# A change to a kernel

A Trainium2 kernel in raw Bass. Each change is traced through the code before it is run; then its result is given, and at the end why.

## The inputs

From the reference program:

~~~python
D_MODEL = 1024
BATCH = 1
SEQ = 256
DEPTH = 1
D_MIX = D_MODEL
CONV_WIDTH = D_MIX // 2
CONV_GROUPS = 8
CONV_K = 3
GLA_WIDTH = D_MIX - CONV_WIDTH
GLA_HEADS = 4
GLA_DV = GLA_WIDTH // GLA_HEADS
GLA_DK = GLA_DV // 2
GLA_RANK = 16
GLA_NORMALIZER = 16.0
GLA_CHUNK = 64
N_EXPERTS = 32
TOP_K = 4
D_FF = D_MODEL
SWIGLU_LIMIT = 7.0
SWIGLU_ALPHA = 1.702
MOE_BLOCK = 256
RMS_EPS = 1e-5
D_IN = 3 * CONV_WIDTH + 2 * GLA_HEADS * GLA_DK + 2 * GLA_WIDTH + GLA_RANK
kernel_name = "hybrid_conv_gla_moe_block"
_drawn_inputs = setup_inputs
def setup_inputs(seed: int = 0) -> dict:
    key = jax.random.key(seed)
    ks = jax.random.split(key, 17)
    f32 = jnp.float32
    def nrm(k, shape, scale):
        return jax.random.normal(k, shape, f32) * scale
    return {
        "x": nrm(ks[0], (BATCH, SEQ, D_MODEL), 1.0),
        "norm_mix_g": 1.0 + nrm(ks[1], (DEPTH, D_MODEL), 0.02),
        "w_in": nrm(ks[2], (DEPTH, D_MODEL, D_IN), D_MODEL ** -0.5),
        "conv_w": nrm(ks[3], (DEPTH, CONV_K, CONV_WIDTH), CONV_K ** -0.5),
        "w_gk_up": nrm(ks[4], (DEPTH, GLA_RANK, GLA_HEADS * GLA_DK), GLA_RANK ** -0.5),
        "b_gk_up": nrm(ks[5], (DEPTH, GLA_HEADS * GLA_DK), 0.1),
        "gla_norm_g": 1.0 + nrm(ks[6], (DEPTH, GLA_DV), 0.02),
        "w_out": nrm(ks[7], (DEPTH, D_MIX, D_MODEL), D_MIX ** -0.5),
        "norm_ffn_g": 1.0 + nrm(ks[8], (DEPTH, D_MODEL), 0.02),
        "w_router": nrm(ks[9], (DEPTH, D_MODEL, N_EXPERTS), D_MODEL ** -0.5),
        "b_router": nrm(ks[10], (DEPTH, N_EXPERTS), 0.01),
        "w_gate_up": nrm(ks[11], (DEPTH, N_EXPERTS, D_MODEL, 2 * D_FF), D_MODEL ** -0.5),
        "b_gate_up": nrm(ks[12], (DEPTH, N_EXPERTS, 2 * D_FF), 0.02),
        "w_down": nrm(ks[13], (DEPTH, N_EXPERTS, D_FF, D_MODEL), D_FF ** -0.5),
        "b_down": nrm(ks[14], (DEPTH, N_EXPERTS, D_MODEL), 0.02),
        "norm_final_g": 1.0 + nrm(ks[15], (D_MODEL,), 0.02),
    }
def setup_inputs(seed=0):
    import zlib
    import numpy as np
    out = dict(_drawn_inputs(seed))
    spreads = {}
    factors = {'gla_norm_g': 3.248,
     'b_router': 2.917,
     'b_gate_up': 6.225,
     'b_down': 7.204,
     'norm_final_g': 2.868}
    for name, (base, spread) in spreads.items():
        noise = np.random.default_rng([zlib.crc32(name.encode()), seed]).standard_normal(out[name].shape)
        drawn = base * np.exp(spread * noise) if base else spread * noise
        out[name] = jnp.asarray(drawn.astype(out[name].dtype))
    for name, factor in factors.items():
        out[name] = (out[name] * factor).astype(out[name].dtype)
    return out
~~~

## The kernel

This version passes the check below. Parts that the changes do not touch are left out, as marked.

~~~python
import numpy as np
import concourse.bass as bass
from concourse import mybir
from contextlib import ExitStack
P = 128
D = 1024
T = 256
TT = T // P
KT = D // P
CONV = 512
CT = CONV // P
TAPS = 3
HEADS = 4
DK = 64
DV = 128
PAIRS = HEADS // 2
CH = 64
NCH = T // CH
RANK = 16
QUAD = 32
# ... lines 21 to 28 left out
BLOCKS = T // SLOTS
EXTRA = T * TOP // SLOTS
# ... lines 31 to 33 left out
COL_BGK, COL_GLA, COL_CONV, COL_FFN = 0, 2, 3, 3 + TAPS * CT
# ... lines 35 to 108 left out
def build(nc, x, x_cols, cols_in, w_qk, w_in, w_gk_down, w_gk_up, w_out, w_router, b_router, w_expert, b_gate_up, w_down_last, b_down, norm_final_g, out):
# ... lines 110 to 119 left out
    with ctx:
        def sem(name):
            return ctx.enter_context(nc.semaphore(name))
        def at(name, shape, offset, dt=f32):
# ... lines 124 to 138 left out
        y_t = at("y_t", [P, KT, T], 8192)
# ... lines 140 to 145 left out
        (p_t, bdn, gates_t, bias_t, ident, ones, before, slot1, gates, rank1, chosen, table,
         cols, ss, ss3, rest, root, var, lnv, rstd, tmp2, eps_c, one_c, n_items, cnt, more, block_c, boff_c, exp_c, place, extra1,
         hot, n_f, lmax, four, ngt, ssh, minus_half) = row((
             ("p_t", [P, T], f32), ("bdn", [P, HALF], f32), ("gates_t", [P, TT, P], f32),
             ("bias_t", [P, 2, F // P, E], f32), ("ident", [P, P], f32),
             ("ones", [P, P], f32), ("before", [P, P], f32), ("slot1", [P, P], f32), ("gates", [P, TT, E], f32),
# ... lines 152 to 154 left out
             ("eps_c", [P, 1], f32), ("one_c", [P, 1], f32), ("n_items", [1, 2], i32), ("cnt", [E, 1], f32),
# ... lines 156 to 166 left out
        gk, la, lb, e_neg, e_rem, k_rem, reset, wgk, gkl = row((
            ("gk", [P, PAIRS, T], f32), ("la", [P, PAIRS, T], f32), ("lb", [P, PAIRS, T], f32),
            ("e_neg", [P, PAIRS, T], f32), ("e_rem", [P, PAIRS, T], f32), ("k_rem", [P, PAIRS, T], f32),
            ("reset", [P, PAIRS * NCH, CH], f32), ("wgk", [P, KT, QUAD], f32), ("gkl", [P, T], f32)),
            slot_at(6), slot_end(6))
        qk, k_dec, q_dec, e_pos, k_row, wgu = row((
            ("qk", [P, 2, PAIRS, T], f32), ("k_dec", [P, PAIRS, 2, T], f32), ("q_dec", [P, PAIRS, T], f32),
            ("e_pos", [P, PAIRS, T], f32), ("k_row", [P, TT, PAIRS * P], f32), ("wgu", [P, PAIRS, P], f32)),
            slot_at(7), slot_end(7))
        h_sums = at("h_sums", [P, 4, 4, P], slot_at(6))
        parts_of = at("parts_of", [P, PARTS, 2, P], slot_at(6) + 8192)
        w_sum = at("w_sum", [P, 4, 2 * P], slot_at(6) + 12288)
        v_row, state, sc = row((
            ("v_row", [P, TT, HEADS * DV], f32), ("state", [P, NCH - 1, PAIRS, 2, DV], f32),
            ("sc", [P, TT, HEADS, P], f32)), slot_at(8), slot_end(8))
        g_t, sil, conv, u_t = row((
            ("g_t", [P, HEADS, T], f32), ("sil", [P, HEADS, T], f32), ("conv", [P, CT, T], f32),
# ... lines 184 to 189 stand in the diff
            ("g_h", [P, GPAD + KT * T], f32), ("u_pad", [P, CT, T + TAPS - 1], f32), ("wr", [P, KT, E], f32),
            ("wr_g", [P, KT, E], f32), ("bc", [P, T], f32), ("parts_sb", [P, P], f32),
            ("ident4", [P, E], f32)), slot_at(10), slot_end(10))
        y_sums = at("y_sums", [P, 2, 4, P], slot_at(10) + 4 * (GPAD + KT * T))
        g_mix = g_h[:, 0:KT]
        h_t = g_h[:, GPAD:GPAD + KT * T].rearrange("p (k t) -> p k t", k=KT)
        y_out = at("y_out", [P, TT, D], slot_at(SPARE[0]))
        g_bc = at("g_bc", [P, D], slot_at(SPARE[0]) + 8192)
        slot1x = at("slot1x", [P, BLOCKS, P], slot_at(SPARE[0]) + 12288)
        act_last = at("act_last", [P, F // P, SLOTS], slot_at(SPARE[0]) + 14336)
        x_t_last = at("x_t_last", [P, KT, SLOTS], slot_at(SPARE[1]))
        p_t_last = at("p_t_last", [P, T], slot_at(SPARE[1]) + 2048)
        def act_of(it):
# ... lines 203 to 207 left out
        bank = [ctx.enter_context(nc.psum_tensor(f"bank{i}", [P, 512], f32)) for i in range(4)]
# ... lines 209 to 231 left out
        s_ol = sem("o_log_ready")
# ... lines 233 to 250 left out
        s_gk = sem("gk_ready")
        s_gkb = sem("gk_biased")
        s_ln = sem("softplus_ready")
        s_cs = sem("log_sums_ready")
        s_ex = sem("decays_ready")
        s_dec = sem("decayed_ready")
        s_kt = sem("k_transposed")
        s_krow = sem("k_row_ready")
        s_kv = sem("kv_ready")
        s_st = sem("state_ready")
        s_sc = sem("scores_ready")
        s_sck = sem("scores_kept")
        s_mask = sem("scores_masked")
        s_o = sem("o_ready")
# ... lines 265 to 270 stand in the diff
        s_ys = sem("y_sum_ready")
        s_wsum = sem("out_weight_sum_ready")
        s_xo = sem("out_product_added")
        s_op = sem("out_projected")
        s_x2 = sem("x2_ready")
        s_parts = sem("partial_logits_ready")
        s_partk = sem("partial_logits_kept")
        s_id4 = sem("stacked_identity_ready")
        s_lg = sem("logits_ready")
        s_lgk = sem("logits_less_max")
        s_le = sem("logits_exp")
        s_cho = sem("chosen_ready")
        s_rk = sem("ranked")
        s_cnt = sem("counted")
# ... lines 285 to 317 left out
        s_yl = sem("last_half_added")
        s_gb = sem("g_final_broadcast")
        s_gbk = sem("g_final_ready")
        s_xg2 = sem("x3_times_g")
        s_sq = sem("x3_squared")
        s_xgx = sem("x3_times_g_again")
        s_sqx = sem("x3_squared_again")
        s_tot = sem("x3_mean_square_ready")
        s_pow = sem("x3_rstd_ready")
        s_fin = sem("out_ready_dve")
        s_fin1 = sem("out_ready_act")
        s_slot1x = sem("slot_table_ready")
        s_out = sem("out_stored")
        s_dve = sem("dve_step")
        s_pool = sem("pool_step")
        PROJ = [(QK, 0), (QK, 1), ("gk", 0), (VV, 0), (VV, 1)]
        OUT_BANK = (1, 2, 7)
        TURN_BANK = ((0, 3), (5, 6))
        def two_tiles(n):
            return bank[n % 4][:, :].rearrange("p (a t) -> p a t", a=2)
        def chunk_view(c, k):
            return ring[mix_slot(c)][:, :].rearrange("p (k n) -> p k n", k=k)
        def w_block(c, m, half):
            return chunk_view(BLOCKED[c], KT)[:, 4 * half:4 * half + 4, 2 * P * m:2 * P * (m + 1)]
        def h_block(half, t):
            return h_t[:, 4 * half:4 * half + 4, t * P:(t + 1) * P]
        def out_block(m, half):
            k = slice(0, CT) if half else slice(CT, KT)
            return ring[mix_slot(WO)][:, :].rearrange("p (q k c) -> p q k c", q=2, k=KT)[:, m, k, :]
        def y_block(half, t):
            k = slice(0, CT) if half else slice(CT, KT)
            return y_t[:, k, t * P:(t + 1) * P]
        def quad_of(x, m, t):
            return x[:, 2 * m:2 * m + 2, t * P:(t + 1) * P]
# ... lines 352 to 357 left out
        def _(sp):
            for i, (k0, k1) in enumerate(FIRST_KS):
                c = slice(GPAD + k0 * T if i else 0, GPAD + k1 * T)
# ... lines 361 to 366 left out
            for c in range(1, MIX_CHUNKS):
# ... lines 368 to 372 left out
                if c == VV:
                    h = slice(0, CHUNK // 2)
                    sp.dma_start(ring[mix_slot(VV)][:, h], src[:, h]).then_inc(s_v0, 16)
                    h = slice(CHUNK // 2, CHUNK)
# ... lines 377 to 379 left out
            def load(it, j, e, c=slice(0, CHUNK)):
                at_c = slice(j % 2 * CHUNK + c.start, j % 2 * CHUNK + c.stop)
# ... lines 382 to 393 left out
                                             s_slot[signal_slot(InLoop(first, odd), 2 * i)], 16)
            for g in [0, 1, 2, 6, 7, 3, 4, 5] + list(range(8, len(LOAD_ORDER))):
                it, j = LOAD_ORDER[g]
                if it in PAIRED:
                    if g == LOOP_FROM * ITEM_CHUNKS:
                        load_loop()
                    continue
                if g > 0:
                    if g < 5:
                        sp.wait_ge(s_prod, PRODUCTS * g)
                    elif g == 5:
                        sp.wait_ge(s_quad, QUADS * len(BLOCKED))
                    elif g == 6:
                        sp.wait_ge(s_o, 2)
                    elif g == 7:
                        sp.wait_ge(s_o, 2)
                    elif g == 8:
                        sp.wait_ge(s_ygla, 2)
                        sp.wait_ge(s_quad, QUADS * len(BLOCKED))
                    elif g == 9:
                        sp.wait_ge(s_prod, PRODUCTS * (len(BLOCKED) + 1))
                    elif g == 10:
                        sp.wait_ge(s_op, 2)
                    elif g == 11:
                        sp.wait_ge(s_lg, 2)
                    elif g not in IN_PARTS:
                        sp.wait_ge(s_used, g - RING + 1)
                    if g in IN_PARTS:
                        parts = IN_PARTS[g]
                        for p in range(parts):
                            if g == 10:
                                if p == 1:
                                    sp.wait_ge(s_op, 3)
                            elif p == parts - 1:
# ... lines 428 to 432 left out
                            load(it, j, it, slice(p * CHUNK // parts, (p + 1) * CHUNK // parts))
                    elif (it, j) in PIECES:
                        ends = PIECES[it, j]
                        for p in range(len(ends) - 1):
                            c = slice(ends[p], ends[p + 1])
                            at_c = slice(j % 2 * CHUNK + ends[p], j % 2 * CHUNK + ends[p + 1])
# ... lines 439 to 463 left out
        def _(pool):
            steps = [0]
            def link(ins):
                steps[0] += 1
                ins.then_inc(s_pool, 1)
                pool.wait_ge(s_pool, steps[0])
            pool.memset(ones[:, :], 1.0).then_inc(s_ones, 1)
# ... lines 471 to 474 left out
            link(pool.memset(eps_c[:, :], EPS))
# ... lines 476 to 482 left out
            link(pool.affine_select(out=before[:, :], in_=ones[:, :], compare_op=ALU.is_gt, fill=0.0,
# ... lines 484 to 498 left out
            for t in range(TT):
                pool.affine_select(out=sc[:, t, :, :], in_=sc[:, t, :, :], compare_op=ALU.is_ge, fill=0.0,
                                   base=0, pattern=[[0, HEADS], [1, P]], channel_multiplier=-1).then_inc(s_mask, 1)
# ... lines 502 to 505 left out
            for t in range(TT):
                c = slice(t, t + 1)
# ... lines 508 to 510 left out
        def _(act_e):
            act_e.preload_act_table_set("natural_log_exp_and_others")
            for i, (k0, k1) in enumerate(FIRST_KS):
                c = slice(k0 * HALF, k1 * HALF)
# ... lines 515 to 521 left out
            def rsqrt(t, total, plus):
                roots[0] += 1
                c = slice(t, t + 1)
                act_e.activation(lnv[:, c], total, ACT.Ln, scale=1.0 / D, bias=plus).then_inc(s_lv, 1)
                act_e.wait_ge(s_lv, roots[0])
                act_e.activation(root[:, c], lnv[:, c], ACT.Exp, scale=-0.5).then_inc(s_rs, 1)
# ... lines 528 to 530 left out
            square_sum(1, y_t[:, 0:4, :].rearrange("p k t -> p (k t)"))
            for t in range(TT):
                act_e.wait_ge(s_ss, t + 1)
                rsqrt(t, ss[:, t:t + 1], eps_c[:, 0:1])
# ... lines 535 to 537 left out
            for i in range(SPLITS):
                c = slice(i % 2 * HALF, (i % 2 + 1) * HALF)
                act_e.dma_start(bdn[i * E:(i + 1) * E, :], b_down[0][:, c]).then_inc(s_bias, 16)
            def keep_v(n):
                i = PROJ[n][1]
                act_e.wait_ge(s_pj, n + 1)
                act_e.activation(v_row[:, i, :], bank[n % 4][:, :], ACT.Copy, scale=rstd[:, i:i + 1]).then_inc(s_pk, 1)
# ... lines 545 to 547 left out
            act_e.activation(lb[:, :, :], la[:, :, :], ACT.Exp, scale=-1.0).then_inc(s_sp, 1)
            act_e.wait_ge(s_sp, 2)
            act_e.activation(la[:, :, :], lb[:, :, :], ACT.Ln, bias=one_c[:, 0:1]).then_inc(s_ln, 1)
            keep_v(3)
            act_e.wait_ge(s_cs, 1)
            act_e.activation(e_pos[:, :, :], lb[:, :, :], ACT.Exp, scale=1.0 / NORMALIZER).then_inc(s_ex, 1)
            act_e.activation(e_neg[:, :, :], lb[:, :, :], ACT.Exp, scale=-1.0 / NORMALIZER).then_inc(s_ex, 1)
            act_e.activation(e_rem[:, :, :], gk[:, :, :], ACT.Exp, scale=1.0 / NORMALIZER).then_inc(s_ex, 1)
# ... lines 556 to 559 left out
            def keep_parts(c):
                act_e.wait_ge(s_quad, QUADS * c)
                keep_part(c, 0, 1, acc_a)
                keep_part(c, 1, 3, acc_c)
                keep_part(c, 2, 4, acc_d)
                keep_part(c, 3, 5, acc_a)
            keep_parts(0)
            act_e.preload_act_table_set("sigmoid_and_others")
            act_e.wait_ge(s_quad, QUADS)
            act_e.activation(sil[:, :, :], g_t[:, :, :], ACT.Sigmoid).then_inc(s_sg, 1)
            act_e.preload_act_table_set("natural_log_exp_and_others")
            keep_parts(1)
            for i in range(2):
                act_e.wait_ge(s_o, i + 1)
# ... lines 574 to 586 stand in the diff
                c0 = k0 % 4 * P
                act_e.copy(h_t[:, k0:k1, t * P:(t + 1) * P],
                           dst_bank[:, c0:c0 + (k1 - k0) * P].rearrange("p (a t) -> p a t", t=P)).then_inc(s_trA, 1)
            def square_part(i, c0, c1, junk):
                act_e.activation(junk, xs[:, 1, c0:c1], ACT.Square, accum_out=ss3[:, i:i + 1]).then_inc(s_ss, 1)
            keep_x2(0, 0, 0, 4, bank[0])
            keep_x2(1, 1, 0, 4, bank[5])
            act_e.wait_ge(s_xo, 9)
            square_part(0, 0, 512, h_t[:, 4:8, P:T])
            act_e.wait_ge(s_x2, 1)
            square_sum(0, out_sum[:, :, :].rearrange("p k n -> p (k n)"))
            act_e.wait_ge(s_ss, TT + 2)
            rsqrt(0, ss[:, 0:1], eps_c[:, 0:1])
            keep_x2(2, 0, 4, 8, bank[3])
# ... lines 601 to 611 left out
            act_e.activation(ex[:, :, :], ex[:, :, :], ACT.Exp).then_inc(s_le, 1)
# ... lines 613 to 619 left out
            def keep_p_t(it):
                act_e.wait_ge(s_pt, it + 1)
                act_e.copy(p_t_of(it)[:, :], bank[3][:, 0:T]).then_inc(s_ptk, 1)
# ... lines 623 to 625 left out
            def sigmoid(it, h):
                act_e.wait_ge(s_gl, it * 2 + (h + 1))
                act_e.activation(act_of(it)[:, 4 * h:4 * h + 4, :], gu_b[:, 0, :, :], ACT.Sigmoid, scale=ALPHA).then_inc(s_sig, 1)
# ... lines 629 to 656 left out
            def squares(h, t, done, junk):
                c = slice(h * QUARTER, (h + 1) * QUARTER)
# ... lines 659 to 694 left out
            def scale(t, c0, c1):
                act_e.activation(y_out[:, t, c0:c1], y_out[:, t, c0:c1], ACT.Copy, scale=rstd[:, t:t + 1]).then_inc(s_fin1, 1)
            act_e.wait_ge(s_xg2, 3)
            act_e.wait_ge(s_pow, 1)
            scale(0, 0, HALF)
            act_e.wait_ge(s_pow, 2)
            scale(1, 0, QUARTER)
            scale(1, HALF, HALF + QUARTER)
        @block.vector
        def _(dve):
            steps = [0]
            def link(ins):
                steps[0] += 1
                ins.then_inc(s_dve, 1)
                dve.wait_ge(s_dve, steps[0])
            made = [0]
            def rstd_of(t, total, plus):
                c = slice(t, t + 1)
                dve.tensor_scalar(var[:, c], total, -0.5 / D, plus, ALU.mult, ALU.add).then_inc(s_rstd, 1)
                dve.wait_ge(s_rs, made[0] // 3 + 1)
                dve.wait_ge(s_rstd, made[0] + 1)
                dve.scalar_tensor_tensor(out=tmp2[:, c], in0=root[:, c], scalar=root[:, c], in1=var[:, c],
                                         op0=ALU.mult, op1=ALU.mult).then_inc(s_rstd, 1)
                dve.wait_ge(s_rstd, made[0] + 2)
                dve.scalar_tensor_tensor(out=rstd[:, c], in0=tmp2[:, c], scalar=1.5, in1=root[:, c],
                                         op0=ALU.add, op1=ALU.mult).then_inc(s_rstd, 1)
                dve.wait_ge(s_rstd, made[0] + 3)
                made[0] += 3
            for i, (k0, k1) in enumerate(FIRST_KS):
                dve.wait_ge(s_xc[i], 16)
                for k in range(k0, k1):
                    dve.tensor_scalar(h_t[:, k, :], h_t[:, k, :], g_mix[:, k:k + 1], None, ALU.mult).then_inc(s_h, 1)
            dve.wait_ge(s_cols, 16)
            dve.wait_ge(s_const, 1)
            for t in range(TT):
                dve.wait_ge(s_ss, t + 1)
                rstd_of(t, ss[:, t:t + 1], -0.5 * EPS)
                dve.tensor_scalar(diag[:, t, :], ident[:, :], rstd[:, t:t + 1], None, ALU.mult).then_inc(s_diag, 1)
            dve.wait_ge(s_bc, 1)
            dve.tensor_copy(bc[:, :], bank[7][:, 0:T]).then_inc(s_bck, 1)
            dve.wait_ge(s_bck, 1)
            def twice(row):
                return row[:, :].rearrange("p (a t) -> p a t", a=1).broadcast_to([P, 2, T])
            def keep_scaled(n):
                what, i = PROJ[n]
                dve.wait_ge(s_pj, n + 1)
                if what == "gk":
                    dve.tensor_tensor(gkl[:, :], bank[n % 4][:, 0:T], bc[:, :], ALU.mult).then_inc(s_pkd, 1)
                    return
                dve.tensor_tensor(qk[:, i, :, :], two_tiles(n), twice(bc), ALU.mult).then_inc(s_pkd, 1)
            def scale_h(t):
                dve.wait_ge(s_pj, PROJ.index((VV, t)) + 1)
                c = slice(t * P, (t + 1) * P)
                dve.tensor_tensor(h_t[:, :, c], h_t[:, :, c], bc[:, c].rearrange("p (k t) -> p k t", k=1).broadcast_to([P, KT, P]),
                                  ALU.mult).then_inc(s_hs, 1)
# ... lines 750 to 756 left out
            def sum_2(c):
                dve.wait_ge(s_sum, SUMS * c + 1)
                dve.wait_ge(s_prod, PRODUCTS * c + 1)
                dve.tensor_tensor(w_block(c, 0, 0), w_sum[:, :, :], w_block(c, 0, 0), ALU.subtract).then_inc(s_sum, 1)
            def sum_4(c):
                dve.wait_ge(s_sum, SUMS * c + 3)
                dve.wait_ge(s_prod, PRODUCTS * c + 2)
                dve.tensor_tensor(w_block(c, 0, 1), w_block(c, 0, 1), w_block(c, 0, 0), ALU.subtract).then_inc(s_sum, 1)
            def quadrant(c, m, t, product, src, part):
                dst = quad_of((g_t, u_t, u_pad[:, :, TAPS - 1:], y_t)[c], m, t)
                dve.wait_ge(s_prod, PRODUCTS * c + product)
                ins = dve.tensor_tensor(dst, src, parts_of[:, part, :, :], ALU.add)
                if BLOCKED[c] in (CC, BB):
                    link(ins)
                    ins = dve.tensor_tensor(dst, dst, quad_of(u_t if BLOCKED[c] == CC else conv, m, t), ALU.mult)
# ... lines 772 to 788 left out
            for a in range(PAIRS):
                ins = dve.tensor_scalar(gk[:, a, :], bank[4][:, a * T:(a + 1) * T], cols[:, a:a + 1], None, ALU.add)
# ... lines 791 to 796 left out
            link(dve.tensor_tensor_scan(out=lb[:, :, :].rearrange("p a t -> p (a t)"),
                                        data0=reset[:, :, :].rearrange("p a t -> p (a t)"),
                                        data1=la[:, :, :].rearrange("p a t -> p (a t)"),
                                        initial=0.0, op0=ALU.mult, op1=ALU.add))
# ... lines 801 to 806 left out
            dve.scalar_tensor_tensor(out=q_dec[:, :, :], in0=qk[:, 0, :, :], scalar=DK ** -0.5, in1=e_pos[:, :, :],
                                     op0=ALU.mult, op1=ALU.mult).then_inc(s_dec, 1)
            dve.wait_ge(s_ex, 2)
            dve.tensor_tensor(k_dec[:, :, 0, :], qk[:, 1, :, :], e_neg[:, :, :], ALU.mult).then_inc(s_dec, 1)
            dve.wait_ge(s_ex, 3)
            dve.tensor_tensor(k_rem[:, :, :], qk[:, 1, :, :], e_rem[:, :, :], ALU.mult).then_inc(s_dec, 1)
# ... lines 813 to 819 left out
            sum_2(0)
# ... lines 821 to 824 left out
            sum_4(0)
# ... lines 826 to 833 left out
            def keep_scores(b):
                dve.wait_ge(s_sc, b + 1)
                src = bank[5 + b][:, :].rearrange("p (a t c) -> p t a c", a=PAIRS, t=TT)
                for c in range(2):
                    r = slice(CH * c, CH * (c + 1))
                    dve.tensor_copy(sc[r, :, b:HEADS:2, r], src[r, :, :, r]).then_inc(s_sck, 1)
            for n in range(NCH - 1):
                dve.wait_ge(s_kv, n + 1)
                kv = bank[(6, 7, 4)[n]][:, :].rearrange("p (a b v) -> p a b v", a=PAIRS, b=2)
                for b in range(2):
                    r = slice(DK * b, DK * (b + 1))
                    if n == 0:
                        ins = dve.tensor_copy(state[r, 0, :, b, :], kv[r, :, b, :])
                    else:
                        for a in range(PAIRS):
                            last = (n + 1) * CH - 1
                            ins = dve.scalar_tensor_tensor(out=state[r, n, a, b, :], in0=state[r, n - 1, a, b, :],
                                                           scalar=e_pos[r, a, last:last + 1], in1=kv[r, a, b, :],
                                                           op0=ALU.mult, op1=ALU.add)
# ... lines 853 to 856 left out
            sum_2(1)
            sum_4(1)
# ... lines 859 to 862 left out
            dve.scalar_tensor_tensor(out=sil[:, :, :], in0=sil[:, :, :], scalar=cols[:, COL_GLA:COL_GLA + 1], in1=g_t[:, :, :],
                                     op0=ALU.mult, op1=ALU.mult).then_inc(s_sil, 1)
# ... lines 865 to 868 left out
            def convolve(i):
                for j in range(TAPS):
                    for c in range(2 * i, 2 * i + 2):
                        w = cols[:, COL_CONV + j * CT + c:COL_CONV + j * CT + c + 1]
                        src = u_pad[:, c, j:j + T]
                        if j == 0:
                            ins = dve.tensor_scalar(conv[:, c, :], src, w, None, ALU.mult)
                        else:
                            ins = dve.scalar_tensor_tensor(out=conv[:, c, :], in0=src, scalar=w, in1=conv[:, c, :],
                                                           op0=ALU.mult, op1=ALU.add)
                    link(ins)
            dve.wait_ge(s_late, 16 * 2)
            dve.tensor_tensor(wr_g[:, :, :], wr[:, :, :],
                              cols[:, COL_FFN:COL_FFN + KT].rearrange("p (k a) -> p k a", a=1).broadcast_to([P, KT, E]),
                              ALU.mult).then_inc(s_wr, 1)
            dve.tensor_reduce(ident4[:, :], ident[:, :].rearrange("p (c e) -> p e c", c=SPLITS), AX.X, ALU.add).then_inc(s_id4, 1)
            dve.wait_ge(s_slot[mix_slot(WO)], 16)
            dve.tensor_tensor(out_sum[:, :, :], out_block(1, 0), out_block(1, 1), ALU.add).then_inc(s_wsum, 1)
            dve.tensor_tensor(out_block(1, 0), out_block(0, 0), out_block(1, 0), ALU.subtract).then_inc(s_wsum, 1)
            sum_2(2)
            sum_4(2)
            dve.wait_ge(s_quad, 2 * QUADS)
            quad_11(2)
            sum_1(3)
            sum_3(3)
            quad_22(2)
            quad_21(2)
            dve.wait_ge(s_quad, 2 * QUADS + 3)
            convolve(1)
            quad_12(2)
            dve.wait_ge(s_quad, 2 * QUADS + 4)
            convolve(0)
            sum_2(3)
            sum_4(3)
# ... lines 903 to 913 stand in the diff
            quad_22(3)
            quad_21(3)
            quad_12(3)
            LAST_BLOCK = PRODUCTS * len(BLOCKED)
            dve.wait_ge(s_quad, QUADS * len(BLOCKED))
            dve.tensor_tensor(h_block(0, 1), y_block(1, 1), y_block(0, 1), ALU.subtract).then_inc(s_ys, 1)
            dve.wait_ge(s_ys, 1)
            dve.tensor_tensor(y_sums[:, 1, :, :], y_block(1, 1), y_sums[:, 0, :, :], ALU.subtract).then_inc(s_ys, 1)
            dve.wait_ge(s_ys, 3)
            dve.wait_ge(s_prod, LAST_BLOCK)
            dve.tensor_tensor(h_block(1, 1), y_block(1, 0), y_sums[:, 1, :, :], ALU.subtract).then_inc(s_ys, 1)
            def add_product(m, t, src):
                c = slice(2 * P * m, 2 * P * (m + 1))
                dve.tensor_tensor(xs[:, t, c], xs[:, t, c], src, ALU.add).then_inc(s_xo, 1)
            dve.wait_ge(s_prod, LAST_BLOCK + 1)
# ... lines 929 to 955 left out
            def choose(t):
                link(dve.scalar_tensor_tensor(out=lg[:, t, :], in0=bank[4][:, t * E:(t + 1) * E], scalar=rstd[:, t:t + 1],
                                              in1=br_bc[:, :], op0=ALU.mult, op1=ALU.add))
# ... lines 959 to 962 left out
            def rank_and_place(t):
                dve.wait_ge(s_rk, t + 1)
                link(dve.scalar_tensor_tensor(out=rank1[:, t, :], in0=bank[5][:, t * E:(t + 1) * E], scalar=1.0,
                                              in1=chosen[:, t, :], op0=ALU.add, op1=ALU.mult))
                dve.tensor_scalar(p_row[:, t, :], slot1[:, 0:SLOTS], rank1[:, t, 0:1], rstd[:, t:t + 1],
                                  ALU.is_equal, ALU.mult).then_inc(s_p0, 1)
# ... lines 969 to 979 left out
            link(dve.tensor_scalar(rest[:, 0:1], rest[:, 1:2], 1.0 / D, EPS, ALU.mult, ALU.add))
            dve.tensor_scalar(rest[:, 1:2], rest[:, 0:1], -0.5, None, ALU.mult).then_inc(s_rest, 1)
# ... lines 982 to 984 left out
            dve.tensor_copy(h_t[:, 6:8, P:T], bank[6][:, 2 * P:4 * P].rearrange("p (a t) -> p a t", a=2)).then_inc(s_trD, 1)
# ... lines 986 to 993 left out
            link(dve.tensor_tensor(ex[:, :, :], ex[:, :, :], chosen[:, :, :], ALU.mult))
            link(dve.tensor_reduce(ngt[:, :], ex[:, :, :], AX.X, ALU.add))
            link(dve.reciprocal(ngt[:, :], ngt[:, :]))
            dve.tensor_tensor(gates[:, :, :], ex[:, :, :],
                              ngt[:, :].rearrange("p (t a) -> p t a", a=1).broadcast_to([P, TT, E]), ALU.mult).then_inc(s_gtk, 1)
            dve.wait_ge(s_gtk, 1)
            def place_rows(e, slots):
                for t in range(TT):
                    dve.tensor_scalar(p_row[:, t, :], slots, rank1[:, t, ds(e, 1)], rstd[:, t:t + 1],
                                      ALU.is_equal, ALU.mult)
            def place_gates(e, slots2):
                for t in range(TT):
                    ins = dve.tensor_scalar(p_gate[:, t, :], slots2, rank1[:, t, ds(e, 1)],
                                            gates[:, t, ds(e, 1)], ALU.is_equal, ALU.mult)
                ins.then_inc(s_p, 1)
            def keep_turned(it):
                dve.wait_ge(s_xT, it + 1)
                g = cols[:, COL_FFN:COL_FFN + KT].rearrange("p (a f s) -> p a f s", a=2, s=1)
                dve.tensor_tensor(x_t_of(it)[:, :, :].rearrange("p (a f) s -> p a f s", a=2),
                                  bank[3][:, :].rearrange("p (f a s) -> p a f s", f=4, a=2),
                                  g.broadcast_to([P, 2, 4, SLOTS]), ALU.mult).then_inc(s_xt, 1)
            dve.tensor_copy(gates4[:, :, :, :], gates[:, :, :].rearrange("p t (a e) -> p t a e", a=1)
                            .broadcast_to([P, TT, SPLITS, E])).then_inc(s_gtk, 1)
            for i in range(2):
                dve.wait_ge((s_xT_a, s_xT)[i], 1)
                f = slice(2 * i, 2 * i + 2)
                dve.tensor_tensor(x_t[:, :, :].rearrange("p (a f) s -> p a f s", a=2)[:, :, f, :],
                                  bank[(2, 4)[i]][:, 0:256].rearrange("p (f a s) -> p a f s", f=2, a=2),
                                  cols[:, COL_FFN:COL_FFN + KT].rearrange("p (a f s) -> p a f s", a=2, s=1)[:, :, f, :]
                                  .broadcast_to([P, 2, 2, SLOTS]), ALU.mult).then_inc((s_xt_a, s_xt)[i], 1)
            place_gates(0, slot1[:, :])
            dve.wait_ge(s_gt, 1)
            dve.tensor_copy(gates_t[:, :, :], bank[6][:, 0:T].rearrange("e (t p) -> e t p", t=TT)).then_inc(s_gtk, 1)
# ... lines 1027 to 1030 left out
            def place_extras():
# ... lines 1032 to 1039 left out
                link(dve.scalar_tensor_tensor(out=place[:, :], in0=place[:, :], scalar=1.0, in1=more[:, :],
                                              op0=ALU.add, op1=ALU.mult))
# ... lines 1042 to 1049 left out
            def activate_half(it, e, h):
# ... lines 1051 to 1062 left out
                dve.scalar_tensor_tensor(out=gu_b[:, 1, :, :], in0=gu_b[:, 1, :, :], scalar=1.0,
                                         in1=gu_b[:, 0, :, :], op0=ALU.add, op1=ALU.mult).then_inc(s_um, 1)
                dve.wait_ge(s_sig, it * 2 + (h + 1))
                dve.wait_ge(s_um, it * 2 + (h + 1))
                dve.tensor_tensor(act_of(it)[:, 4 * h:4 * h + 4, :], act_of(it)[:, 4 * h:4 * h + 4, :], gu_b[:, 1, :, :],
                                  ALU.mult).then_inc(s_av, 1)
# ... lines 1069 to 1092 left out
            def times_g(h, t, done):
                def part(x):
                    return x.rearrange("p (a n) -> p a n", a=2)[:, :, h * QUARTER:(h + 1) * QUARTER]
                dve.tensor_tensor(part(y_out[:, t, :]), y2[t][:, :, h * QUARTER:(h + 1) * QUARTER], part(g_bc[:, :]),
                                  ALU.mult).then_inc(done, 1)
# ... lines 1098 to 1126 left out
            link(dve.tensor_scalar(tmp2[:, :], ssh[:, 0, :], 1.0 / D, EPS, ALU.mult, ALU.add))
            def mean_square(t):
                c = slice(t, t + 1)
                dve.wait_ge(s_sq, 3 + t)
                dve.tensor_scalar(var[:, c], ssh[:, 1, c], 1.0 / D, tmp2[:, c], ALU.mult, ALU.add).then_inc(s_tot, 1)
# ... lines 1132 to 1136 left out
            dve.tensor_scalar(y_out[:, 0, HALF:D], y_out[:, 0, HALF:D], rstd[:, 0:1], None, ALU.mult).then_inc(s_fin, 1)
            dve.wait_ge(s_pow, 2)
            for nn in range(2):
                c0 = nn * HALF + QUARTER
                dve.scalar_tensor_tensor(out=y_out[:, 1, c0:c0 + QUARTER], in0=y2[1][:, nn, QUARTER:HALF], scalar=rstd[:, 1:2],
                                         in1=g_bc[:, c0:c0 + QUARTER], op0=ALU.mult, op1=ALU.mult).then_inc(s_fin, 1)
        @block.tensor
        def _(pe):
            mm = nc.tensor.matmul
            pe.wait_ge(s_ones, 1)
            for _ in range(8):
                mm(bank[7][:, 0:P], ones[:, :], ones[:, :], start=True, stop=True)
            pe.wait_ge(s_const, 1)
            def project_gk():
                pe.wait_ge(s_small, 16 * 2)
                for r in range(KT * QUAD // P):
                    for c in range(P // QUAD):
                        k = r * (P // QUAD) + c
                        ins = mm(bank[2][c * QUAD:(c + 1) * QUAD, 0:T], wgk[:, k, :], h_t[:, k, :],
                                 start=r == 0, stop=r == KT * QUAD // P - 1)
                ins.then_inc(s_pj, 1)
            def project_v(t, ks):
                w = chunk_view(VV, KT)
                for k in ks:
# ... lines 1161 to 1166 left out
                    ins = mm(bank[(3, 0)[t]][:, :], h_t[:, k, t * P:(t + 1) * P], w[:, k, :], start=k == 0, stop=k == KT - 1)
                if KT - 1 in ks:
                    ins.then_inc(s_pj, 1)
            def multiply(acc, w, h, first, last):
                for m in range(2):
                    for k in range(4):
                        ins = mm(acc[:, m, :], w[:, k, m * P:(m + 1) * P], h[:, k, :],
                                 start=first and m == 0 and k == 0, stop=last and k == 3, skip_group_check=True)
                ins.then_inc(s_prod, 1)
            def project_blocked(c):
                quads, parts, sums = QUADS * c, PARTS * c, SUMS * c
                pe.wait_ge(s_slot[mix_slot(BLOCKED[c])], 16)
                if c == 0:
                    pe.wait_ge(s_pkd, 3)
                    pe.wait_ge(s_hs, 1)
                else:
                    pe.wait_ge(s_part, parts)
# ... lines 1184 to 1189 stand in the diff
                    pe.wait_ge(s_ts, 1)
                else:
                    pe.wait_ge(s_quad, quads)
                multiply(acc_c, w_sum, h_sums[:, 0, :, :], True, False)
                pe.wait_ge(s_sum, sums + 2)
                if c == 0:
                    pe.wait_ge(s_pk, 2)
                    pe.wait_ge(s_ts, 2)
                multiply(acc_d, w_block(c, 1, 0), h_sums[:, 1, :, :], True, False)
                pe.wait_ge(s_sum, sums + 3)
                pe.wait_ge(s_part, parts + 1)
                if c == 0:
                    pe.wait_ge(s_ts, 3)
                multiply(acc_a, w_block(c, 0, 0), h_sums[:, 2, :, :], False, True)
                pe.wait_ge(s_part, parts + 3)
                if c == 0:
                    pe.wait_ge(s_ts, 4)
                multiply(acc_d, w_block(c, 1, 1), h_sums[:, 3, :, :], False, True)
                pe.wait_ge(s_sum, sums + 4)
                if c == 1:
# ... lines 1210 to 1213 left out
            def project_qk(ms, ks):
                w = chunk_view(QK, KT)
                for k in ks:
                    pe.wait_ge(s_h, k + 1)
                    for m in ms:
                        ins = mm(bank[m // 2][:, m % 2 * T:(m % 2 + 1) * T], w[:, k, m * P:(m + 1) * P], h_t[:, k, :],
# ... lines 1220 to 1230 left out
            for t in range(TT):
                ins = mm(bank[7][:, t * P:(t + 1) * P], ones[:, :], diag[:, t, :], start=True, stop=True)
# ... lines 1233 to 1235 left out
            for a in range(PAIRS):
                ins = mm(bank[4][:, a * T:(a + 1) * T], wgu[:, a, :], gkl[:, :], start=True, stop=True)
# ... lines 1238 to 1248 left out
            def outer(n, a):
                r = slice(CH * (n % 2), CH * (n % 2 + 1))
                for b in range(2):
                    h = 2 * a + b
                    ins = mm(bank[(6, 7, 4)[n]][DK * b:DK * (b + 1), h * DV:(h + 1) * DV],
                             k_row[r, n // 2, a * P + b * DK:a * P + (b + 1) * DK],
                             v_row[r, n // 2, h * DV:(h + 1) * DV], start=True, stop=True)
# ... lines 1256 to 1262 left out
            for b in range(2):
                if b == 1:
                    pe.wait_ge(s_st, 1)
                r = slice(DK * b, DK * (b + 1))
                for a in range(PAIRS):
                    for t in range(TT):
                        for c in range(2):
                            c0 = (a * TT + t) * P + c * CH
                            tokens = slice(t * P + c * CH, t * P + (c + 1) * CH)
                            ins = mm(bank[5 + b][c * CH:(c + 1) * CH, c0:c0 + CH], k_dec[r, a, 0, tokens],
# ... lines 1273 to 1276 left out
            for b in range(2):
                for a in range(PAIRS):
                    for t in range(TT):
                        h = 2 * a + b
                        c0 = a * T + t * P
                        mm(bank[(7, 4)[b]][:, c0:c0 + P], v_row[:, t, h * DV:(h + 1) * DV], sc[:, t, h, :],
                           start=a == 0 and t == 0, stop=False, skip_group_check=True)
            for a in range(PAIRS):
                for n in range(1, NCH):
                    for b in range(2):
                        r = slice(DK * b, DK * (b + 1))
                        c0 = a * T + n * CH
                        ins = mm(bank[(7, 4)[b]][:, c0:c0 + CH], state[r, n - 1, a, b, :], q_dec[r, a, n * CH:(n + 1) * CH],
                                 start=False, stop=a == 1 and n == NCH - 1, skip_group_check=True)
# ... lines 1291 to 1300 stand in the diff
                for _ in range(n):
                    mm(bank[1][:, 0:P], ones[:, :], before[:, :], start=True, stop=True)
            def multiply_rows(acc, y, w, first, last):
                for k in range(CT):
                    ins = mm(acc, y[:, k, :], w[:, k, :], start=first and k == 0, stop=last and k == CT - 1, skip_group_check=True)
                ins.then_inc(s_prod, 1)
            def out_project_blocked():
                multiply_rows(out_a, y_block(0, 0), out_block(0, 0), True, False)
                pe.wait_ge(s_wsum, 1)
                pe.wait_ge(s_ys, 1)
                multiply_rows(out_c, y_sums[:, 0, :, :], out_sum, True, False)
                pe.wait_ge(s_quad, QUADS * 3 + 3)
                multiply_rows(out_b, y_block(1, 0), out_block(0, 1), True, True)
                pe.wait_ge(s_wsum, 2)
                pe.wait_ge(s_ys, 2)
                multiply_rows(out_d, h_block(0, 1), out_block(1, 0), True, False)
# ... lines 1317 to 1326 left out
            def out_project(t, q, js):
# ... lines 1328 to 1332 left out
                for k in js:
                    ins = mm(dst[:, c0:c0 + 256], y_t[:, k, t * P:(t + 1) * P], w[:, k, :], start=k == 0, stop=k == KT - 1)
# ... lines 1335 to 1341 left out
            def logits(t, k0, k1):
                for k in range(k0, k1):
                    ins = mm(bank[4][:, t * E:(t + 1) * E], h_t[:, k, t * P:(t + 1) * P], wr_g[:, k, :],
# ... lines 1345 to 1347 left out
            def logits_in_parts():
                for i in range(KT // SPLITS):
                    for c in range(SPLITS):
                        k = i * SPLITS + c
                        ins = mm(bank[4][c * E:(c + 1) * E, P:2 * P], wr_g[:, k, :], h_t[:, k, 0:P],
                                 start=i == 0, stop=i == KT // SPLITS - 1)
                ins.then_inc(s_parts, 1)
            def sum_parts():
                pe.wait_ge(s_partk, 1)
                mm(bank[4][:, 0:E], parts_sb[:, :], ident4[:, :], start=True, stop=True).then_inc(s_lg, 1)
            def gather(ts=range(TT)):
                for t in ts:
                    for a in range(2):
                        ins = mm(bank[3][a * SLOTS:(a + 1) * SLOTS, :], p_row[:, t, :], xs[:, t, a * HALF:(a + 1) * HALF],
# ... lines 1362 to 1388 left out
            mm(bank[5][:, 0:E], before[:, :], chosen[:, 0, :], start=True, stop=True).then_inc(s_rk, 1)
# ... lines 1390 to 1399 left out
            mm(bank[5][:, E:2 * E], ones[:, :], chosen[:, 0, :], start=True, stop=False)
            gather([0])
            pe.wait_ge(s_cho, 2)
            mm(bank[5][:, E:2 * E], before[:, :], chosen[:, 1, :], start=False, stop=True).then_inc(s_rk, 1)
            for t in range(TT):
                ins = mm(bank[7][0:E, 256:257], chosen[:, t, :], ones[:, 0:1], start=t == 0, stop=t == TT - 1)
# ... lines 1406 to 1429 left out
            def count_extras():
                pe.wait_ge(s_more, 1)
                mm(bank[3][0:E, 0:nb], before[0:E, 0:E], more[:, :], start=True, stop=True)
                mm(bank[3][0:E, nb:2 * nb], ones[0:E, 0:E], more[:, :], start=True, stop=True)
                mm(bank[3][0:1, 64:64 + nb], ones[0:E, 0:1], more[:, :], start=True, stop=True).then_inc(s_pref, 1)
            def fill_table():
                pe.wait_ge(s_hot, 1)
                for a in range(2):
                    for b in range(nb):
                        ins = mm(bank[3][0:1, 128 + a * EXTRA:128 + (a + 1) * EXTRA],
# ... lines 1440 to 1442 left out
            def start_sums():
                pe.wait_ge(s_gtk, 3)
                pe.wait_ge(s_bias, 16 * (1 + SPLITS))
                for t in range(TT):
                    for nn in range(2):
                        i = 2 * t + nn
                        mm(y_ps[t][nn][:, :], gates_t[i * E:(i + 1) * E, t, :], bdn[i * E:(i + 1) * E, :],
                           start=False, stop=False, skip_group_check=True, tile_position=(i * E, 0))
            def gate_up(it, j, ks):
# ... lines 1452 to 1456 left out
                for kk in ks:
# ... lines 1458 to 1462 left out
                    for a in range(2):
                        ins = mm(bank[h][a * SLOTS:(a + 1) * SLOTS, :], x_t_of(it)[:, k, :], w[:, kk, a, :],
# ... lines 1465 to 1471 left out
            def down(it, j, ks):
# ... lines 1473 to 1476 left out
                for kk in ks:
# ... lines 1478 to 1480 left out
                    for a in range(2):
                        ins = mm(bank[0][a * SLOTS:(a + 1) * SLOTS, :], act_of(it)[:, k, :], w[:, kk, a, :],
# ... lines 1483 to 1508 left out
            def scatter(it):
# ... lines 1510 to 1514 left out
                for t in range(TT):
                    for nn in range(2):
                        r = slice(nn * SLOTS, (nn + 1) * SLOTS)
                        mm(y_ps[t][nn][:, :], p_t_of(it)[r, t * P:(t + 1) * P], z[r, :],
                           start=first, stop=False, skip_group_check=True).then_inc(s_y, 1)
            def products(it, following):
# ... lines 1521 to 1555 left out
                if known in ROWS_AT:
                    t = ROWS_AT.index(known)
                    for nn in range(2):
                        mm(y_ps[t][nn][:, :], ident[:, :], xs[:, t, nn * HALF:(nn + 1) * HALF],
                           start=False, stop=False, skip_group_check=True)
            def broadcast_g(h):
                for k in range(4 * h, 4 * h + 4):
                    ins = mm(bank[3][:, k % 4 * P:(k % 4 + 1) * P], ident[0:KT, k:k + 1].broadcast_to([KT, P]), g8[:, :],
                             start=True, stop=True)
                ins.then_inc(s_gb, 1)
            def down_half(h, ks):
                w = ring[expert_slot(E - 1, 4 + h)][:, :].rearrange("p (k a n) -> p k a n", k=KT, a=2)
                for k in ks:
                    if k * BY_K in PIECES[E - 1, 4 + h]:
                        pe.wait_ge(s_piece[E - 1, 4 + h][PIECES[E - 1, 4 + h].index(k * BY_K)], 16)
                    for a in range(2):
                        ins = mm(bank[1 - h][a * SLOTS:(a + 1) * SLOTS, 0:QUARTER], act_last[:, k, :], w[:, k, a, :],
                                 start=k == 0, stop=k == KT - 1)
                return ins
            def scatter_half(h, done):
                for t in range(TT):
                    for nn in range(2):
                        r = slice(nn * SLOTS, (nn + 1) * SLOTS)
                        c = slice(h * QUARTER, (h + 1) * QUARTER)
                        mm(y_ps[t][nn][:, c], p_t_last[r, t * P:(t + 1) * P], z[r, c],
# ... lines 1581 to 1649 left out
def _lay_out(inputs):
# ... lines 1651 to 1656 left out
    g_mix = np.pad(np.asarray(inputs["norm_mix_g"]).reshape(KT, P).T, ((0, 0), (0, GPAD - KT)))
    columns = np.asarray(inputs["x"])[0].T.reshape(KT, P, T).transpose(1, 0, 2).reshape(P, KT * T)
    first = [np.concatenate([g_mix, columns[:, 0:FIRST_KS[0][1] * T]], axis=1)]
    laid["x_cols"] = np.concatenate([b.reshape(-1) for b in first + [columns[:, k0 * T:k1 * T] for k0, k1 in FIRST_KS[1:]]])
    down = np.zeros((P, KT, QUAD), w.dtype)
    down[:, :, 0:RANK] = w[:, :, 6 * CONV:6 * CONV + RANK]
    laid["w_gk_down"] = down.reshape(P, KT * QUAD)
    up = np.zeros((P // QUAD, QUAD, HEADS * DK), w.dtype)
    up[:, 0:RANK] = np.asarray(inputs["w_gk_up"])[0]
    laid["w_gk_up"] = up.reshape(P, HEADS * DK)
# ... lines 1667 to 1679 left out
def kernel(**inputs):
# ... lines 1681 to 1691 left out
    args.append(nc.dram_tensor("out", (1, T, D), _mybir.dt.float32, kind="ExternalOutput").ap())
# ... lines 1693 to 1695 left out
~~~

## The check

Each version is built for the chip and then run in the instruction-level simulator with its race detector on. The run must end, and the outputs must be finite and agree with the reference within bounds. A version can fail by a data race, a semaphore race, a deadlock, NaN or inf, wrong values, a read of memory that it has not written, or a refusal by the build. The simulator fills memory that was never written with NaN and refuses most reads of bytes that still belong to an earlier tile.

## Change 1, to the kernel above

~~~diff
--- before.py
+++ after.py
@@ -184,6 +184,7 @@
             ("u_t", [P, CT, T], f32)), slot_at(9), slot_end(9))
         o_r = g_t
         o_sq = y_t[:, 0:CT, :]
+        root_o = y_t[:, CT, :]
         junk = at("junk", [P, D], slot_at(9))
         diag = at("diag", [P, TT, P], slot_at(9) + 2 * 4096)
         g_h, u_pad, wr, wr_g, bc, parts_sb, ident4 = row((
@@ -265,6 +266,8 @@
         s_osq = sem("o_squared")
         s_ms = sem("o_mean_ready")
         s_or = sem("o_rsqrt_ready")
+        s_orb = sem("o_rsqrt_spread")
+        s_osil = sem("o_times_silu_ready")
         s_sg = sem("sigmoid_of_g_ready")
         s_sil = sem("silu_ready")
         s_ygla = sem("y_gla_ready")
@@ -574,13 +577,10 @@
                 act_e.activation(o_sq[:, 2 * i:2 * i + 2, :], bank[(7, 4)[i]][:, :].rearrange("p (a t) -> p a t", a=2),
                                  ACT.Square).then_inc(s_osq, 1)
             keep_parts(2)
-            for i in range(2):
-                act_e.wait_ge(s_ms, i + 1)
-                o = o_r[:, 2 * i:2 * i + 2, :]
-                act_e.activation(o, bank[5 + i][:, :].rearrange("p (a t) -> p a t", a=2), ACT.Ln,
-                                 scale=1.0 / DV, bias=eps_c[:, 0:1]).then_inc(s_ol, 1)
-                act_e.wait_ge(s_ol, i + 1)
-                act_e.activation(o, o, ACT.Exp, scale=-0.5).then_inc(s_or, 1)
+            act_e.wait_ge(s_ms, 1)
+            act_e.activation(root_o, bank[5][:, 0:T], ACT.Ln, scale=1.0 / DV, bias=eps_c[:, 0:1]).then_inc(s_ol, 1)
+            act_e.wait_ge(s_ol, 1)
+            act_e.activation(root_o, root_o, ACT.Exp, scale=-0.5).then_inc(s_or, 1)
             keep_parts(3)
             def keep_x2(n, t, k0, k1, dst_bank):
                 act_e.wait_ge(s_tr, n + 1)
@@ -903,11 +903,16 @@
             dve.wait_ge(s_sil, 1)
             for i in range(2):
                 r = slice(2 * i, 2 * i + 2)
-                dve.wait_ge(s_or, i + 1)
-                link(dve.tensor_tensor(o_r[:, r, :], bank[(7, 4)[i]][:, :].rearrange("p (a t) -> p a t", a=2),
-                                       o_r[:, r, :], ALU.mult))
-                dve.tensor_tensor(y_t[:, CT + i:KT:2, :], o_r[:, r, :], sil[:, i:HEADS:2, :],
-                                  ALU.mult).then_inc(s_ygla, 1)
+                dve.wait_ge(s_o, i + 1)
+                dve.tensor_tensor(o_r[:, r, :], bank[(7, 4)[i]][:, :].rearrange("p (a t) -> p a t", a=2), sil[:, i:HEADS:2, :],
+                                  ALU.mult).then_inc(s_osil, 1)
+            dve.wait_ge(s_orb, 1)
+            for i in range(2):
+                r = slice(2 * i, 2 * i + 2)
+                dve.wait_ge(s_osil, i + 1)
+                dve.scalar_tensor_tensor(out=y_t[:, CT + i:KT:2, :], in0=o_r[:, r, :], scalar=1.0 / QUAD,
+                                         in1=bank[(6, 5)[i]][:, :].rearrange("p (a t) -> p a t", a=2),
+                                         op0=ALU.mult, op1=ALU.mult).then_inc(s_ygla, 1)
             dve.wait_ge(s_ygla, 2)
             dve.tensor_tensor(y_sums[:, 0, :, :], y_block(0, 1), y_block(0, 0), ALU.subtract).then_inc(s_ys, 1)
             quad_11(3)
@@ -1184,6 +1189,8 @@
                     pe.wait_ge(s_quad, quads - 3)
                 multiply(acc_a, w_block(c, 0, 0), h_block(0, 0), True, False)
                 multiply(acc_b, w_block(c, 0, 1), h_block(1, 0), True, True)
+                if c == 3:
+                    spread_o_roots()
                 pe.wait_ge(s_sum, sums + 1)
                 if c == 0:
                     pe.wait_ge(s_pk, 1)
@@ -1291,10 +1298,17 @@
                         if a == 1 and n == NCH - 1:
                             ins.then_inc(s_o, 1)
             project_blocked(2)
-            for i in range(2):
-                pe.wait_ge(s_osq, i + 1)
-                mm(bank[5 + i][:, :], ones[:, :], o_sq[:, 2 * i:2 * i + 2, :].rearrange("p a t -> p (a t)"),
-                   start=True, stop=True).then_inc(s_ms, 1)
+            pe.wait_ge(s_osq, 2)
+            for h in range(HEADS):
+                ins = mm(bank[5][h * QUAD:(h + 1) * QUAD, 0:T], ones[:, 0:QUAD], o_sq[:, h, :], start=True, stop=True)
+            ins.then_inc(s_ms, 1)
+            def spread_o_roots():
+                pe.wait_ge(s_or, 1)
+                for h in range(HEADS):
+                    r = slice(h * QUAD, (h + 1) * QUAD)
+                    ins = mm(bank[(6, 5)[h // 2]][:, h % 2 * T:(h % 2 + 1) * T], ones[r, :], root_o[r, :],
+                             start=True, stop=True, tile_position=(h * QUAD, 0))
+                ins.then_inc(s_orb, 1)
             project_blocked(3)
             pe.wait_ge(s_ygla, 2)
             def idle(n):
~~~

### Trace

1. The diff, hunk by hunk.
   - Layout: `root_o = y_t[:, CT, :]`, a [128, 256] f32 view of block 4 of `y_t`.
   - Semaphores: `s_orb` and `s_osil` are added.
   - ACT: two Ln/Exp pairs over [128, 2, 256] (banks 5 and 6 into `o_r`) become one pair over [128, 256], from `bank[5][:, 0:T]` into `root_o`. `s_ms`, `s_ol` and `s_or` now each reach 1.
   - DVE: o times silu goes into `o_r` from banks 7 and 4 after `s_o`. After `s_orb`, `scalar_tensor_tensor` combines `o_r`, 1/32 and bank 6 or 5 into `y_t`.
   - PE in `project_blocked`: at c == 3 a call to `spread_o_roots()` follows the second product.
   - PE: mean sums use four column tiles of bank 5. The spread uses four 32-row tiles into bank 6 (h = 0, 1) and bank 5 (h = 2, 3).

2. Does `root_o` destroy anything live? `o_sq` is `y_t[:, 0:4]`, so block 4 is outside it. The c = 3 quadrants write `y_t` at `2 * m:2 * m + 2`, blocks 0 to 3. The final DVE write with i = 0 covers blocks 4 and 6, including `root_o`. Its last reader is the spread, and `dve.wait_ge(s_orb, 1)` precedes that write. Placements in left-out lines 140 to 145 could alias these bytes; nothing printed shows that they do.

3. Who writes `root_o` first? ACT's Ln writes all 128 partitions and 256 columns. Exp follows `act_e.wait_ge(s_ol, 1)`, so the same-engine read is fenced. The Ln input is bank 5, columns 0 to 255, with quadrant h written by `mm(bank[5][h * QUAD:(h + 1) * QUAD, 0:T], ones[:, 0:QUAD], ...)` for h = 0..3. All quadrants are covered. The increment on h = 3 serves all four, since the Trainium skill's tensor engine page says that matmuls complete in program order.

4. Is the head order kept? Banks 7 and 4 hold b = 0 and 1, with a at column a*256. Hence `o_sq` index 2b + a is head 2a + b. Spread index h = 0, 1 goes to bank 6 (b = 0) at a = 0, 1; h = 2, 3 goes to bank 5 (b = 1). The last operation reads `(6, 5)[i]`, `sil[:, i:HEADS:2, :]` and `o_r[:, 2i:2i+2]`, which are the same heads. `y_t[:, CT + i:KT:2, :]` is blocks 4, 6 or 5, 7, as before.

5. Is the scale right? The column-tile sums give 32 equal rows per head. The spread contracts `ones[r, :]` (32 x 128) with `root_o[r, :]` (32 x 256), which yields 32 times the root. The scalar is 1.0/QUAD = 1/32. The value is right.

6. ACT squares out of banks 7 and 4, while DVE now reads them after only `s_o`. Can those reads meet? PE performs `pe.wait_ge(s_osq, 2)` before the sums and before `project_blocked(3)`. DVE has passed `sum_4(3)`, which contains `dve.wait_ge(s_prod, PRODUCTS * c + 2)`, with that product issued inside block 3. Both squares have therefore finished. The overlap is excluded by a chain through PE.

7. The `o_r` overwrite. `o_r` is `g_t`, read by the silu operation that increments `s_sil`, and `dve.wait_ge(s_sil, 1)` stands before the writes. The read-back has `dve.wait_ge(s_osil, i + 1)`, for 1 and then 2. Each DVE instruction has one PSUM input and a 4-byte SBUF output, which is legal.

8. Is there a cycle? PE in block 3 has issued products 1 and 2, then waits `s_or` at 1. ACT raises it after `keep_parts(2)` and `s_ms`, both served by earlier PE and DVE work, and before `keep_parts(3)`. DVE's `sum_2(3)` and `sum_4(3)` need only products 1 and 2. DVE then needs `s_o` and `s_orb`; PE issues the spread without needing `s_ygla`. The later PE waits `sums + 1` and `quads` are for work already ahead of the new DVE block. `pe.wait_ge(s_ygla, 2)` comes after block 3. No printed edge closes a loop.

9. Reuse of banks 5 and 6 against other engines. The spread overwrites bank 5 after ACT read it, ordered by `s_or`. Their later use comes after `pe.wait_ge(s_ygla, 2)`, and `s_ygla` completes only after DVE has read both. Where `acc_a` to `acc_d` lie is in left-out lines, but the old code filled whole banks 5 and 6 between blocks 2 and 3 and left the sums to be read during block 3.

10. The spread by hand, PE against itself:
   - h = 0: rows 0-31, tile (0, 0), bank 6, columns 0-255, all 128 output partitions.
   - h = 1: rows 32-63, tile (32, 0), bank 6, columns 256-511, all 128 partitions.
   - h = 2: rows 64-95, tile (64, 0), bank 5, columns 0-255.
   - h = 3: rows 96-127, tile (96, 0), bank 5, columns 256-511.
   Nothing stands between these matmuls; the only increment is `ins.then_inc(s_orb, 1)` on h = 3. Are h = 0 and h = 1 ordered in their PSUM accesses? They use disjoint row groups, and the tensor engine page gives starts about 4 ns apart for such tiles, each streaming its 256 columns. In-order completion does not prevent that overlap.

11. Does disjointness of columns save it? The Trainium skill's PSUM page says that different row tiles may not access one bank at the same time, that software must keep them apart, and that two such writes of one tiling mode into one bank and quadrant raise the collision error at four or more fp32 columns per matmul. Here there are 256 columns and all four quadrants are shared. Bank 6 takes the 0 and 32 tiles; bank 5 takes the 64 and 96 tiles.

12. Does printed code elsewhere put row tiles together? Scores use rows `DK * b` into `bank[5 + b]`; the state products use `(7, 4)[b]`; `outer` changes rows with n and also changes bank. `scatter` pairs rows nn with `y_ps[t][nn]`. Those row halves go to separate destinations. The mean sums of step 3 are column tiles with full contraction, which may share a bank in disjoint quadrants. The spread is the one printed place where neighbouring matmuls of different row tiles share a bank.

13. Weighing. Arithmetic, head order, ACT/DVE ordering and semaphore progress all close. The remaining fault is the unordered pair h = 0 and h = 1 in bank 6, met first, and the same for h = 2 and h = 3 in bank 5. It holds on every schedule, since the four are issued back to back. The forecast is a PSUM bank conflict reported as a race; the doubt is whether the detector models row tiles within TensorE.

Verdict before the run: it fails with a data race (chance of passing: 35 in 100).

### Result

The version failed with a data race.

~~~text
PsumBankConflict: PSUM bank conflict (core 0): PE WRITE(y1) and the earlier PE WRITE(y1) both use PSUM bank 6, partitions 0-31, and nothing orders them: the earlier instruction is PE instruction #309 and engine PE is only synchronized with PE instructions through #292. PSUM collision: two Tensor Engine matmuls from different row tiles (stationary operands at SBUF partitions 0 and 32, tiling mode 32x128) write the same PSUM bank quadrant (partitions 0-127 and 0-127) without ordering. The PE array runs different row tiles of one tiling mode concurrently; on trn2 this is NRT error 1004 (PSUM_COLLISION) at 4 or more fp32 columns per matmul and silently wrong sums at 1-2 columns.
Prior Instruction I-2094 :  PE Matmult wait:S[o_rsqrt_ready]>=1 out=[dt.float32@y1_set:[[1024, 128], [1, 256]]] in=[dt.float32@y_t_56_set+1024:[[2048, 32], [1, 256]], dt.float32@ones_71_set:[[128, 32], [1, 128]]] start_tensor_calc=True stop_tensor_calc=True tile_size=(32, 128) tile_position=(0, 0) 
Current Instruction I-2095 :  PE Matmult out=[dt.float32@y1_set+256:[[1024, 128], [1, 256]]] in=[dt.float32@y_t_56_set+66560:[[2048, 32], [1, 256]], dt.float32@ones_71_set+4096:[[128, 32], [1, 128]]] start_tensor_calc=True stop_tensor_calc=True tile_size=(32, 128) tile_position=(32, 0) 
~~~

## Trying a fix

Steps 10 and 11 found it. The message's I-2094 is h = 0 (tile_position (0, 0)) and I-2095 is h = 1 (tile_position (32, 0)), both into bank 6; h = 2 and h = 3 repeat the slip in bank 5. A completion wait must separate each pair.

~~~diff
--- before.py
+++ after.py
@@ -907,5 +907,5 @@
                 dve.tensor_tensor(o_r[:, r, :], bank[(7, 4)[i]][:, :].rearrange("p (a t) -> p a t", a=2), sil[:, i:HEADS:2, :],
                                   ALU.mult).then_inc(s_osil, 1)
-            dve.wait_ge(s_orb, 1)
+            dve.wait_ge(s_orb, 2)
             for i in range(2):
                 r = slice(2 * i, 2 * i + 2)
@@ -1305,9 +1305,13 @@
             def spread_o_roots():
                 pe.wait_ge(s_or, 1)
-                for h in range(HEADS):
-                    r = slice(h * QUAD, (h + 1) * QUAD)
-                    ins = mm(bank[(6, 5)[h // 2]][:, h % 2 * T:(h % 2 + 1) * T], ones[r, :], root_o[r, :],
-                             start=True, stop=True, tile_position=(h * QUAD, 0))
-                ins.then_inc(s_orb, 1)
+                for a in range(2):
+                    if a == 1:
+                        pe.wait_ge(s_orb, 1)
+                    for b in range(2):
+                        h = 2 * b + a
+                        r = slice(h * QUAD, (h + 1) * QUAD)
+                        ins = mm(bank[(6, 5)[b]][:, a * T:(a + 1) * T], ones[r, :], root_o[r, :],
+                                 start=True, stop=True, tile_position=(h * QUAD, 0))
+                    ins.then_inc(s_orb, 1)
             project_blocked(3)
             pe.wait_ge(s_ygla, 2)
~~~

The order becomes h = 0, 2, a wait for s_orb at 1, then h = 1, 3. Neighbours in a round use different banks, and the wait orders both earlier writes before the next round. s_orb now reaches 2, so DVE waits for 2. The PE wait depends only on matmuls already issued, so it adds no deadlock. The remaining doubt is a placement in left-out lines that overlaps root_o, or a second conflict hidden by the first. Chance of passing: 88 in 100.

The patched version passed the check.

The pass confirms that a completion wait between the two pairs clears both banks; the patched version was not run on a chip. The patch cures the fault and gives up the overlap of the two pairs, keeping that within each. "A completion wait must separate each pair" is too strong: a separate bank per row tile would also do, once DVE had read o from banks 7 and 4.

## Why change 1 failed

The rule is stated by the PSUM page of the Trainium skill: different row tiles may not access one bank at the same time, and software must keep them apart. Before the change, each mean-sum matmul contracted all 128 partitions and filled its own bank, 5 or 6, so no row tiles met.

A chip would be harmed too: that page measured error 1004 at four or more fp32 columns per matmul, and these write 256. This kernel on a chip is not run.

The trace in hindsight. The forecast was right. Step 10 decided it by listing row tile, bank, columns and partitions for each h; step 11 supplied the rule. The result settles the doubt of step 13, "whether the detector models row tiles within TensorE": it does. One detail of step 4 is false: the last operation, the `scalar_tensor_tensor`, reads `o_r` and bank 6 or 5 but not `sil`, which the earlier `tensor_tensor` into `o_r` reads; the head order that step 4 concludes still holds. Steps 2 and 9 rested partly on left-out lines, the buffer placements and where `acc_a` to `acc_d` lie. The race left the arithmetic of steps 4 and 5 untested in the failing version; the patched version keeps the same head map and the 1/32 scalar, and its outputs agreed with the reference within bounds.

To carry over. When small-K matmuls of one tiling mode run at different row tiles, set by where the operands start in SBUF, list the PSUM bank and quadrants of each, and where two share a bank and quadrant use separate banks or put a completion wait or an explicit drain between them; disjoint columns and in-order completion do not protect them.
